# A change to a kernel

A Trainium2 kernel in Tile for eight cores. Each change is traced through the code before it is run; then its result is given, and at the end why.

## The inputs

From the reference program:

~~~python
D_MODEL = 1024
BATCH = 1
SEQ = 2048
DEPTH = 1
D_MIX = D_MODEL
HEAD_DIM = 64
N_Q_HEADS = 8
N_KV_HEADS = 2
Q_PER_KV = N_Q_HEADS // N_KV_HEADS
D_ATTN = N_Q_HEADS * HEAD_DIM
D_CONV = D_MIX - D_ATTN
CONV_WIDTH = 31
WINDOW = 128
BLOCK = 128
N_BUCKETS = 32
MAX_EXACT = N_BUCKETS // 2
MAX_DISTANCE = 128
D_FF = int(math.ceil(8 * D_MODEL / 3 / 256) * 256)
EPS = 1e-6
D_Q = N_Q_HEADS * HEAD_DIM
D_KV = N_KV_HEADS * HEAD_DIM
D_IN = D_Q + 2 * D_KV + 2 * D_CONV
kernel_name = "hymba_conformer_swa_sink_hybrid"
_drawn_inputs = setup_float32
def setup_float32(seed: int = 0) -> dict:
    key = jax.random.key(0)
    ks = jax.random.split(key, 20)
    f = jnp.float32
    nrm = lambda k, shp, sc: jax.random.normal(k, shp, f) * sc
    gain = lambda k, n: 1.0 + 0.05 * jax.random.normal(k, (n,), f)
    return {
        "x": jax.random.normal(ks[0], (BATCH, SEQ, D_MODEL), f),
        "mix_pre_g": gain(ks[1], D_MODEL),
        "mix_post_g": gain(ks[2], D_MODEL),
        "ffn_pre_g": gain(ks[3], D_MODEL),
        "ffn_post_g": gain(ks[4], D_MODEL),
        "w_in": nrm(ks[5], (D_MODEL, D_IN), D_MODEL ** -0.5),
        "conv_dw": nrm(ks[6], (CONV_WIDTH, D_CONV), CONV_WIDTH ** -0.5),
        "conv_dw_b": nrm(ks[7], (D_CONV,), 0.02),
        "conv_ln_g": gain(ks[8], D_CONV),
        "conv_ln_b": nrm(ks[9], (D_CONV,), 0.02),
        "w_conv_pw": nrm(ks[10], (D_CONV, D_CONV), D_CONV ** -0.5),
        "attn_sinks": nrm(ks[11], (N_Q_HEADS,), 0.5),
        "rel_bias": nrm(ks[12], (N_BUCKETS, N_Q_HEADS), 0.5),
        "w_out": nrm(ks[13], (D_MIX, D_MODEL), D_MIX ** -0.5),
        "w_gate": nrm(ks[14], (D_MODEL, D_FF), D_MODEL ** -0.5),
        "w_up": nrm(ks[15], (D_MODEL, D_FF), D_MODEL ** -0.5),
        "w_down": nrm(ks[16], (D_FF, D_MODEL), D_FF ** -0.5),
    }
def setup_float32(seed=0):
    import zlib
    import numpy as np
    out = dict(_drawn_inputs(seed))
    spreads = {}
    factors = {'conv_ln_b': 3.676, 'attn_sinks': 8.0}
    for name, (base, spread) in spreads.items():
        noise = np.random.default_rng([zlib.crc32(name.encode()), seed]).standard_normal(out[name].shape)
        drawn = base * np.exp(spread * noise) if base else spread * noise
        out[name] = __import__('jax').numpy.asarray(drawn.astype(out[name].dtype))
    for name, factor in factors.items():
        out[name] = (out[name] * factor).astype(out[name].dtype)
    return out
def setup_inputs():
    return {k: jnp.asarray(v).astype(jnp.bfloat16) for k, v in setup_float32(0).items()}
~~~

## The kernel

This version passes the check below.

~~~python
import math
import ml_dtypes
import numpy as np
import concourse.bass as bass
from concourse import mybir
from concourse.libnrt import PhysicalAddress, get_dma_mask_from_physical, logical_to_physical_core_id
BF = mybir.dt.bfloat16
F32 = mybir.dt.float32
ACTF = mybir.ActivationFunctionType
ALU = mybir.AluOpType
AX = mybir.AxisListType
ET = mybir.EngineType
P = 128
D = 1024
DFF = 2816
NJ = DFF // P
FA = 1920
EPS = 1e-6
NEG = -1e30
def input_shard_spec():
    return {}
def _bucket(d):
    if d < 16:
        return d
    v = 16 + int(math.log(d / 16) / math.log(128 / 16) * 16)
    return min(v, 31)
def _consts():
    bf = ml_dtypes.bfloat16
    c = np.zeros((P, 352), np.float32)
    c[:, 0:128] = np.eye(P)
    c[:, 128:256] = np.eye(P)[::-1]
    for p in range(P):
        c[p, 256 + p % 32] = 1.0
    for j in range(4):
        for m in range(8):
            c[4 * m + j, 288 + j * 8 + m] = 0.5
    e = np.zeros((33, 384), np.float32)
    for i in range(384):
        d = 255 - i
        if 0 <= d < 128:
            e[_bucket(d), i] = 1.0
        else:
            e[32, i] = 1.0
    f = np.zeros((8, P, 2), np.float32)
    f[1:, :, 0] = 1.0
    f[0, :, 1] = NEG
    return c.astype(bf), e.astype(bf), f
def kernel(tc, ins, outs):
    nc = tc.nc
    with nc.allow_non_contiguous_dma(reason="small parameter vectors"):
        with (
            tc.tile_pool(name="sb", bufs=1) as sb,
            tc.tile_pool(name="wk", bufs=2) as wk,
            tc.tile_pool(name="psum", bufs=1, space=bass.MemoryType.PSUM) as pp,
        ):
            _body(tc, nc, ins, outs[0], sb, wk, pp)
def _body(tc, nc, ins, out, sb, wk, pp):
    x = ins["x"]
    cst_np, e_np, f_np = _consts()
    cst_d = nc.inline_tensor(cst_np, name="cst_d")
    e_d = nc.inline_tensor(e_np, name="e_d")
    f_d = nc.inline_tensor(f_np, name="f_d")
    r_d = nc.dram_tensor("rline", (8, 384), BF)
    pid = nc.sync.partition_id()
    pe, ve, ac, po = nc.tensor, nc.vector, nc.scalar, nc.gpsimd
    def ps(shape, tag, dt=F32):
        return pp.tile(shape, dt, name="ps_" + tag, tag=tag, bufs={"A": 2, "B": 2, "S": 2, "T": 1, "C": 1}[tag])
    def tl(shape, name, dt=BF, tag=None):
        return sb.tile(shape, dt, name=name, tag=tag or name, bufs=1)
    win = tl([P, 8, 1792], "win", tag="big")
    wg = tl([P, 8, FA], "wg", tag="wgt")
    wu = tl([P, 8, FA], "wu")
    ar1 = tl([P, 8192], "ar1", tag="arena1")
    ar2 = tl([P, 8192], "ar2", tag="arena2")
    wo = tl([P, 8, D], "wo", tag="arena3")
    prob = ar1[:, 0:4096].rearrange("p (b h k) -> p b h k", b=2, h=8)
    hb1 = ar1[:, 4096:6144].rearrange("p (h k) -> p h k", h=8)
    hb0 = ar1[:, 6144:7168].rearrange("p (h k) -> p h k", h=8)
    xh = ar1[:, 7168:8192]
    wd = ar2[:, 0:4096].rearrange("p (m c) -> p m c", c=32)
    xT = ar2[:, 4096:7168].rearrange("p (c t) -> p c t", c=8)
    sq = ar2[:, 7168:8192].rearrange("p (c t) -> p c t", c=4)
    ar4 = tl([P, 7424], "ar4", tag="arena4")
    y = ar4[:, 0:1024].rearrange("p (c t) -> p c t", c=4)
    mixT = ar4[:, 1024:3072].rearrange("p (c t) -> p c t", c=8)
    wpw = ar4[:, 3072:5120].rearrange("p (c n) -> p c n", c=4)
    qT = ar4[:, 5120:6144].rearrange("p (g t) -> p g t", g=4)
    abw = ar4[:, 6144:6656].rearrange("p (a t) -> p a t", a=4)
    kT = ar4[:, 6656:7040]
    v = ar4[:, 7040:7424].rearrange("p (t d) -> p t d", t=3)
    ar5 = tl([P, 10496], "ar5", tag="arena5")
    xn2 = ar5[:, 0:2048].rearrange("p (b d) -> p b d", b=2)
    pt2 = ar5[:, 2048:4096].rearrange("p (b d) -> p b d", b=2)
    sh4 = ar5[:, 4096:8704].rearrange("p (b d) -> p b d", b=4)
    th2 = ar5[:, 8704:9280].rearrange("p (b d) -> p b d", b=2)
    hc2 = ar5[:, 9280:9856].rearrange("p (b d) -> p b d", b=2)
    abs_ = ar5[:, 9856:10368].rearrange("p (a t) -> p a t", a=2)
    wsc = ar5[:, 10368:10496]
    fin_a = tl([P, D], "fin_a")
    cst = tl([P, 352], "cst")
    ident, anti = cst[:, 0:128], cst[:, 128:256]
    xo = tl([P, 2, D], "xo")
    hnT = tl([P, 8, 256], "hnT")
    gpost = tl([P, 2, D], "gpost")
    gpre = tl([P, 2, 8], "gpre")
    nhalf = tl([P, 4], "nhalf", F32)
    ew = ar1[0:33, 512:896]
    rba = tl([33, 8], "rba")
    dwn = ar1[0:32, 896:1408]
    flg = tl([P, 2], "flg", F32)
    cvec = ar1[0:12, 1792:1920]
    snk = tl([P, 8], "snk")
    rsb = ar1[0:8, 1408:1792]
    win_d = ins["w_in"].rearrange("(p c) n -> p c n", c=8)
    wg_d = ins["w_gate"].rearrange("(p c) n -> p c n", c=8)
    wu_d = ins["w_up"].rearrange("(p c) n -> p c n", c=8)
    order = tc.manual_schedule(engines={ET.PE, ET.SP, ET.DVE, ET.Activation, ET.Pool})
    order.__enter__()
    ac.dma_start(out=win[:, 0:4, 512:768], in_=win_d[:, 0:4, 512:768])
    ac.dma_start(out=rba[0:32, :], in_=ins["rel_bias"][:, :])
    ac.dma_start(out=ew, in_=e_d[:, :])
    ac.dma_start(out=cst[:], in_=cst_d[:, :])
    ac.dma_start(out=gpre[:, 0, :], in_=ins["mix_pre_g"].rearrange("(p c) -> p c", c=8))
    nc.sync.dma_start(out=xo[:, 0, :], in_=x[0, bass.ds(pid * 256, 128), :])
    nc.sync.dma_start(out=xh, in_=x[0, bass.ds((pid * 256 + 1920) % 2048, 128), :])
    nc.sync.dma_start(out=xo[:, 1, :], in_=x[0, bass.ds(pid * 256 + 128, 128), :])
    nc.sync.dma_start(out=flg[:], in_=f_d[bass.ds(pid, 1), :, :].rearrange("a p f -> (a p) f"))
    nc.sync.dma_start(out=win[:, 4:8, 512:768], in_=win_d[:, 4:8, 512:768])
    zer = ar1[:, 0:512]
    ve.memset(zer, 0.0)
    ve.memset(dwn, 0.0)
    ve.memset(rba[32:33, :], NEG)
    ve.memset(nhalf[:], -0.5)
    po.dma_start(out=dwn[1:32, :], in_=ins["conv_dw"][:, :])
    for i, n in enumerate(["conv_dw_b", "conv_ln_g", "conv_ln_b"]):
        po.dma_start(out=cvec[4 * i : 4 * i + 4, :], in_=ins[n].rearrange("(c p) -> c p", p=P))
    po.dma_start(out=snk[:], in_=ins["attn_sinks"][:].unsqueeze(0).to_broadcast([P, 8]))
    po.dma_start(out=gpre[:, 1, :], in_=ins["ffn_pre_g"].rearrange("(p c) -> p c", c=8))
    def rstd(dst, s0, s1=None, eps=D * EPS):
        if s1 is None:
            po.tensor_scalar(dst, s0, D * EPS, None, ALU.add)
        else:
            po.tensor_scalar(dst, s1, s0, eps, ALU.add, ALU.add)
        po.tensor_tensor(dst, dst, nhalf[:, 0:1], ALU.pow)
    def warm(n, tag="B", src=None):
        wps = ps([P, 512], tag)
        for _ in range(n):
            w = zer if src is None else src
            pe.matmul(wps[:], lhsT=w[:, 0:128], rhs=w, start=True, stop=True)
    warm(5)
    rps = ps([8, 384], "C")
    pe.matmul(rps[:], lhsT=rba[:], rhs=ew, start=True, stop=True)
    ve.tensor_copy(rsb, rps[:])
    nc.sync.dma_start(out=r_d[:, :], in_=rsb)
    nc.sync.dma_start(out=win[:, :, 0:512], in_=win_d[:, :, 0:512])
    for lo in (0, 256):
        for base in (1280, 768):
            nc.sync.dma_start(
                out=win[:, :, base + lo : base + lo + 256], in_=win_d[:, :, base + lo : base + lo + 256]
            )
        if lo == 0:
            nc.sync.dma_start(out=hb1, in_=bass.AP(r_d, 0, [[1, P], [384, 8], [1, 256]]))
    nc.sync.dma_start(out=wo[0:64, 0:4, :], in_=ins["w_out"][0:256, :].rearrange("(g p) n -> p g n", p=64))
    nc.sync.dma_start(out=wo[64:128, 0:4, :], in_=ins["w_out"][256:512, :].rearrange("(g p) n -> p g n", p=64))
    nc.sync.dma_start(out=wpw, in_=ins["w_conv_pw"].rearrange("(c p) n -> p c n", p=P))
    nc.sync.dma_start(out=wo[:, 4:8, :], in_=ins["w_out"][512:1024, :].rearrange("(c p) n -> p c n", p=P))
    nc.sync.dma_start(out=gpost[:, 0, :], in_=ins["mix_post_g"][:].unsqueeze(0).to_broadcast([P, D]))
    for a, b in ((0, 640), (640, 1280), (1280, 1920)):
        nc.sync.dma_start(out=wg[:, :, a:b], in_=wg_d[:, :, a:b])
        nc.sync.dma_start(out=wu[:, :, a:b], in_=wu_d[:, :, a:b])
    nc.sync.dma_start(out=gpost[:, 1, :], in_=ins["ffn_post_g"][:].unsqueeze(0).to_broadcast([P, D]))
    warm(2)
    wsp = ps([P, 16, 8], "C")
    for g in range(16):
        for j in range(4):
            pe.matmul(
                wsp[32 * j : 32 * j + 32, g, :],
                lhsT=dwn[:, 32 * g : 32 * g + 32],
                rhs=cst[0:32, 288 + 8 * j : 296 + 8 * j],
                start=True, stop=True,
            )
    gpf = tl([P, 2, 8], "gpf", F32)
    cv = tl([P, 3, 4], "cv", F32)
    cvh = tl([P, 2, 4], "cvh", F32)
    nsnk = tl([P, 8], "nsnk", F32)
    def wd_part(c, eng=ve):
        eng.tensor_tensor(
            wd[:, 32 * c : 32 * c + 32, :],
            wsc[:, 32 * c : 32 * c + 32].unsqueeze(2).to_broadcast([P, 32, 32]),
            cst[:, 256:288].unsqueeze(1).to_broadcast([P, 32, 32]),
            ALU.mult,
        )
    def transpose8(xn, tags):
        tp = [ps([P, n, P], tag, BF) for n, tag in zip((5, 3), tags)]
        xnv = xn.rearrange("t (p c) -> t c p", c=8)
        for c in range(8):
            pe.transpose(tp[c // 5][:, c % 5, :], xnv[:, c, :], ident)
        return tp
    def scale_evac(dst, tp, gi):
        ve.tensor_tensor(
            dst[:, 0:5, :], tp[0][:], gpre[:, gi, 0:5].unsqueeze(2).to_broadcast([P, 5, P]), ALU.mult
        )
        for c in range(5, 8):
            ac.activation(dst[:, c, :], tp[1][:, c - 5, :], ACTF.Copy, scale=gpf[:, gi, c : c + 1])
    ssx = tl([P, 6], "ssx", F32)
    rsx = tl([P, 4], "rsx", F32)
    xsrc = [xh, xo[:, 0, :], xo[:, 1, :]]
    xns, tps = {}, {}
    def x_stat(t):
        junk = wk.tile([P, D], BF, name="junk", bufs=1)
        if t < 2:
            ac.activation(junk[:, 0:576], xsrc[t][:, 0:576], ACTF.Square, accum_out=ssx[:, t : t + 1])
            jk2 = wk.tile([P, 512], BF, name="tmp")
            ve.scalar_tensor_tensor(
                jk2[:, 0:448], xsrc[t][:, 576:D], 1.0, xsrc[t][:, 576:D], ALU.mult, ALU.mult,
                accum_out=ssx[:, 3 + t : 4 + t],
            )
            rstd(rsx[:, t : t + 1], ssx[:, t : t + 1], ssx[:, 3 + t : 4 + t])
        else:
            ac.activation(junk[:], xsrc[t], ACTF.Square, accum_out=ssx[:, t : t + 1])
            rstd(rsx[:, t : t + 1], ssx[:, t : t + 1])
    def x_scale(t):
        xns[t] = xn2[:, int(t == 0), :]
        if t == 0:
            ve.tensor_scalar(xns[t], xsrc[t], rsx[:, 0:1], flg[:, 0:1], ALU.mult, ALU.mult)
        else:
            ve.tensor_scalar(xns[t], xsrc[t], rsx[:, t : t + 1], None, ALU.mult)
    def x_evac(t):
        scale_evac(xT[:, :, t * P : (t + 1) * P], tps[t], 0)
    x_stat(1)
    ve.tensor_scalar(gpre[:, 0, :], gpre[:, 0, :], 32.0, None, ALU.mult)
    ve.tensor_copy(gpf[:, 0, :], gpre[:, 0, :])
    warm(3)
    x_stat(0)
    x_scale(1)
    tps[1] = transpose8(xns[1], "SS")
    cvp = ps([P, 12], "T", BF)
    pe.transpose(cvp[:], cvec, ident[0:12, 0:12])
    x_stat(2)
    x_scale(0)
    tps[0] = transpose8(xns[0], "AB")
    x_evac(1)
    x_evac(0)
    ac.copy(cv, cvp[:].rearrange("p (i c) -> p i c", i=3))
    ac.copy(wsc, wsp[:].rearrange("p a b -> p (a b)"))
    def v_tile(t, vp):
        for c in range(8):
            pe.matmul(vp, lhsT=xT[:, c, t * P : (t + 1) * P], rhs=win[:, c, 640:768], start=c == 0, stop=c == 7)
    def k_cols(t0, n, kp):
        for c in range(8):
            pe.matmul(kp, lhsT=win[:, c, 512:640], rhs=xT[:, c, t0 : t0 + n], start=c == 0, stop=c == 7)
    def q_tile(t, tag):
        qp = ps([P, 4, P], tag)
        for g in range(4):
            for c in range(8):
                for a in range(2):
                    pe.matmul(
                        qp[64 * a : 64 * a + 64, g, :],
                        lhsT=win[:, c, a * 256 + g * 64 : a * 256 + g * 64 + 64],
                        rhs=xT[:, c, (t + 1) * P : (t + 2) * P], start=c == 0, stop=c == 7,
                    )
        ac.mul(qT[:, :, t * P : (t + 1) * P], qp[:], 0.125)
    vp = ps([P, 2, P], "B")
    v_tile(1, vp[:, 1, :])
    v_tile(0, vp[:, 0, :])
    kp = ps([P, 256], "T")
    k_cols(0, 256, kp[:])
    ac.copy(v[:, 0:2, :], vp[:])
    ac.copy(kT[:, 0:256], kp[:])
    wd_part(0)
    q_tile(0, "A")
    x_scale(2)
    tps[2] = transpose8(xns[2], "AB")
    po.tensor_scalar(nsnk[:], snk[:], -1.0, None, ALU.mult)
    po.tensor_scalar(cvh[:], cv[:, 1:3, :], 0.5, None, ALU.mult)
    po.tensor_scalar(gpre[:, 1, :], gpre[:, 1, :], 32.0, None, ALU.mult)
    po.tensor_copy(gpf[:, 1, :], gpre[:, 1, :])
    wd_part(1)
    wd_part(2)
    wd_part(3, po)
    x_evac(2)
    def kv_b(kv, part):
        if part == 0:
            k_cols(256, P, kv[:, 0, :])
            return
        v_tile(2, kv[:, 1, :])
        ac.copy(kT[:, 256:384], kv[:, 0, :])
        ac.copy(v[:, 2, :], kv[:, 1, :])
    mx = tl([P, 2, 8], "mx", F32)
    nm = tl([P, 2, 8], "nm", F32)
    sm = tl([P, 2, 8], "sm", F32)
    es = tl([P, 2, 8], "es", F32)
    rd = tl([P, 2, 8], "rd", F32)
    spd = {}
    def s_mm(b, gp, tags="SS"):
        sps = spd[b, gp] = [ps([P, 2, 256], tag) for tag in tags]
        for a in range(2):
            h0 = a * 4 + gp * 2
            if b == 0:
                pe.matmul(sps[a][:, :, 0:128], lhsT=anti, rhs=hb0[:, h0 : h0 + 2, :],
                          start=True, stop=False, skip_group_check=True)
                pe.matmul(sps[a][:, :, 128:256], lhsT=anti, rhs=hb1[:, h0 : h0 + 2, 128:256],
                          start=False, stop=False, skip_group_check=True)
            else:
                pe.matmul(sps[a][:], lhsT=anti, rhs=hb1[:, h0 : h0 + 2, :],
                          start=True, stop=False, skip_group_check=True)
        for gi in range(2):
            for a in range(2):
                pe.matmul(
                    sps[a][:, gi, :],
                    lhsT=qT[64 * a : 64 * a + 64, gp * 2 + gi, b * P : (b + 1) * P],
                    rhs=kT[64 * a : 64 * a + 64, b * P : b * P + 256],
                    start=False, stop=gi == 1, skip_group_check=True,
                )
    def s_max(b, gp, a):
        hs = slice(a * 4 + gp * 2, a * 4 + gp * 2 + 2)
        ve.tensor_reduce(mx[:, b, hs], spd[b, gp][a][:], AX.X, ALU.max)
        ve.scalar_tensor_tensor(nm[:, b, hs], mx[:, b, hs], -1.0, nsnk[:, hs], ALU.mult, ALU.min)
    def s_exp(b, gp, a):
        for gi in range(2):
            h = a * 4 + gp * 2 + gi
            ac.activation(
                prob[:, b, h, :], spd[b, gp][a][:, gi, :], ACTF.Exp,
                bias=nm[:, b, h : h + 1], accum_out=sm[:, b, h : h + 1],
            )
    def norm_es(b):
        ve.tensor_tensor(es[:, b, :], nm[:, b, :], nsnk[:], ALU.subtract)
        ac.activation(es[:, b, :], es[:, b, :], ACTF.Exp)
    def norm_sum(b):
        ve.tensor_tensor(sm[:, b, :], sm[:, b, :], es[:, b, :], ALU.add)
        ve.reciprocal(rd[:, b, :], sm[:, b, :])
    def norm_p(b, hs, act=()):
        for h in hs:
            if h in act:
                ac.activation(prob[:, b, h, :], prob[:, b, h, :], ACTF.Copy, scale=rd[:, b, h : h + 1])
                continue
            ve.tensor_scalar(prob[:, b, h, :], prob[:, b, h, :], rd[:, b, h : h + 1], None, ALU.mult)
    yps, glus = {}, {}
    glu_cols = [(96, 160, 0, 157), (253, 131, 157, 128)]
    def glu(c, t):
        x0, n, _, _ = glu_cols[t]
        ap_ = ps([P, n], "A")
        gp_ = ps([P, n], "B")
        for k in range(8):
            pe.matmul(gp_[:], lhsT=win[:, k, 1280 + c * P : 1408 + c * P], rhs=xT[:, k, x0 : x0 + n], start=k == 0, stop=k == 7)
        for k in range(8):
            pe.matmul(ap_[:], lhsT=win[:, k, 768 + c * P : 896 + c * P], rhs=xT[:, k, x0 : x0 + n], start=k == 0, stop=k == 7)
        th = th2[:, c % 2, 0:n]
        ac.activation(th, gp_[:], ACTF.Tanh, scale=0.5)
        glus[c, t] = th, ap_
    def glu_m(c, t):
        n = glu_cols[t][1]
        th, ap_ = glus[c, t]
        ve.scalar_tensor_tensor(hc2[:, c % 2, 0:n], th, 1.0, ap_[:], ALU.add, ALU.mult)
    def glu_sh(c, t, on=None):
        _, n, s0, w = glu_cols[t]
        hc = hc2[:, c % 2, 0:n]
        sh = sh4[:, c, :].rearrange("p (g t) -> p g t", g=4)
        eng = [ve.tensor_copy] * 16
        on_pool = (2, 6, 10, 14) if c == 3 else (2, 4, 6, 10, 12, 14) if t == 0 or c else (0, 1, 2, 3, 4, 6, 8, 10, 11, 12, 13, 14)
        on_act = (9, 15) if t == 0 or c else ()
        for idx in on_pool:
            eng[idx] = po.tensor_copy
        for idx in on_act:
            eng[idx] = ac.copy
        for gg in range(4):
            for j in range(4):
                idx = gg * 4 + j
                if on is not None and (idx in on_pool) != (on == "pool"):
                    continue
                eng[idx](sh[32 * j : 32 * j + 32, gg, s0 : s0 + w], hc[32 * gg : 32 * gg + 32, j : j + w])
    def taps(c, t):
        sh = sh4[:, c, :].rearrange("p (g t) -> p g t", g=4)
        if c == 0:
            yps[t] = ps([P, 4, P], "CT"[t])
        for m in range(8):
            for gg in range(4):
                pe.matmul(
                    yps[t][32 * gg : 32 * gg + 32, c, :],
                    lhsT=wd[:, (4 * c + gg) * 8 + m, :],
                    rhs=sh[:, gg, 1 + 4 * m + t * P : 129 + 4 * m + t * P],
                    start=m == 0, stop=m == 7,
                )
    def taps_y(c, t):
        ac.activation(y[:, c, t * P : (t + 1) * P], yps[t][:, c, :], ACTF.Identity, bias=cv[:, 0, c : c + 1])
    def taps_sq(t, cs):
        ts = slice(t * P, (t + 1) * P)
        ve.tensor_tensor(sq[:, cs, ts], y[:, cs, ts], y[:, cs, ts], ALU.mult)
    ptd = {}
    trs = {}
    def trp(b, a, tag, evac=True):
        tp = ps([P, 2, 4, P], tag, BF)
        for hf in range(2):
            for g in range(4):
                pe.transpose(tp[:, hf, g, :], prob[:, b, a * 4 + g, hf * P : (hf + 1) * P], ident)
        pt = ptd[b, a] = pt2[:, a, :].rearrange("p (f g q) -> p f g q", f=2, g=4)
        trs[b, a] = pt, tp[:]
        if evac:
            ac.copy(pt, tp[:])
    ops = {}
    def pv(b, tag, evac=True):
        op = ops[b] = ps([P, 4, P], tag)
        for hf in range(2):
            for a in range(2):
                pe.matmul(
                    op[64 * a : 64 * a + 64].rearrange("p g q -> p (g q)"),
                    lhsT=v[:, b + hf, 64 * a : 64 * a + 64],
                    rhs=ptd[b, a][:, hf].rearrange("p g q -> p (g q)"),
                    start=hf == 0, stop=hf == 1,
                )
        if evac:
            pv_evac(b)
    def pv_evac(b):
        ve.tensor_copy(mixT[:, 0:4, b * P : (b + 1) * P], ops[b][:])
    mps = {}
    def wout_half(t, ks, ns=(0, 1)):
        if t not in mps:
            mps[t] = [ps([P, 512], "AB"[n]) for n in range(2)]
        for n in ns:
            for k in ks:
                pe.matmul(
                    mps[t][n][:], lhsT=mixT[:, k, t * P : (t + 1) * P], rhs=wo[:, k, n * 512 : (n + 1) * 512],
                    start=k == 0, stop=k == 7,
                )
    onec = tl([P, 1], "onec")
    ve.memset(onec[:], 1.0 / 512)
    abb, stp, abp = {}, {}, {}
    def ln_stats(t):
        stp[t] = ps([P, 2], "C")
        for i, src in enumerate((y, sq)):
            for c in range(4):
                pe.matmul(
                    stp[t][:, i : i + 1], lhsT=src[:, c, t * P : (t + 1) * P], rhs=onec[:], start=c == 0, stop=c == 3
                )
    def ln_a(t):
        st = wk.tile([P, 4], F32, name="st")
        ve.tensor_scalar(st[:, 0:1], stp[t][:, 0:1], -1.0, None, ALU.mult)
        ve.scalar_tensor_tensor(st[:, 2:3], st[:, 0:1], stp[t][:, 0:1], stp[t][:, 1:2], ALU.mult, ALU.add)
        po.tensor_scalar(st[:, 2:3], st[:, 2:3], 0.0, EPS, ALU.max, ALU.add)
        po.tensor_tensor(st[:, 3:4], st[:, 2:3], nhalf[:, 0:1], ALU.pow)
        abb[t] = st
    def ln_b(t):
        st = abb[t]
        rb = st[:, 3:4].to_broadcast([P, P])
        ve.tensor_copy(abw[:, 2 * t, :], rb)
        ve.tensor_tensor(abw[:, 2 * t + 1, :], rb, st[:, 0:1].to_broadcast([P, P]), ALU.mult)
    def ln_bcast(t):
        abp[t] = ps([P, 2, P], "C")
        for i in range(2):
            pe.matmul(abp[t][:, i, :], lhsT=abw[:, 2 * t + i, :], rhs=ident, start=True, stop=True)
    def ln_z(t):
        ts = slice(t * P, (t + 1) * P)
        ve.tensor_copy(abs_[:, :, ts], abp[t][:])
        ve.tensor_tensor(y[:, :, ts], y[:, :, ts], abs_[:, 0, ts].unsqueeze(1).to_broadcast([P, 4, P]), ALU.mult)
        ve.tensor_tensor(y[:, :, ts], y[:, :, ts], abs_[:, 1, ts].unsqueeze(1).to_broadcast([P, 4, P]), ALU.add)
    def ln_silu(t, cs=range(4)):
        ts = slice(t * P, (t + 1) * P)
        for c in cs:
            ac.activation(y[:, c, ts], y[:, c, ts], ACTF.Silu, bias=cv[:, 2, c : c + 1], scale=cv[:, 1, c : c + 1])
    th32 = ar2[:, 7168:8192].bitcast(F32).rearrange("p (c t) -> p c t", c=4)
    zz = ar1[:, 6144:6656].rearrange("p (c t) -> p c t", c=4)
    def ln_half(t):
        ts = slice(t * P, (t + 1) * P)
        for c in range(2):
            ac.activation(
                th32[:, c, :], y[:, c, ts], ACTF.Tanh, bias=cvh[:, 1, c : c + 1], scale=cvh[:, 0, c : c + 1]
            )
        for c in (2, 3, 0, 1):
            ve.tensor_scalar(zz[:, c, :], y[:, c, ts], cvh[:, 0, c : c + 1], cvh[:, 1, c : c + 1], ALU.mult, ALU.add)
        ac.activation(th32[:, 2:4, :], zz[:, 2:4, :], ACTF.Tanh)
    def ln_silu_t(t, c):
        ts = slice(t * P, (t + 1) * P)
        ve.scalar_tensor_tensor(y[:, c : c + 2, ts], th32[:, c : c + 2, :], 1.0, zz[:, c : c + 2, :], ALU.add, ALU.mult)
    def pointwise(t):
        ts = slice(t * P, (t + 1) * P)
        cp = ps([P, 4, P], "CS"[t])
        for k in range(4):
            for m in range(4):
                pe.matmul(
                    cp[:, m, :], lhsT=wpw[:, k, m * P : (m + 1) * P], rhs=y[:, k, ts],
                    start=k == 0 and m == 0, stop=k == 3, skip_group_check=True,
                )
        ve.tensor_copy(mixT[:, 4:8, ts], cp[:])
    sst, rst = {}, {}
    mgd = {}
    def mid_a(t):
        mp = mps[t]
        ss = sst[t] = wk.tile([P, 6], F32, name="ss")
        rs = rst[t] = wk.tile([P, 2], F32, name="rs")
        mg = mgd[t] = wk.tile([P, 2, 512], BF, name="mg", bufs=1)
        for n in range(2):
            junk = wk.tile([P, D], BF, name="junk", bufs=1)
            ac.activation(junk[:, 0:512], mp[n][:], ACTF.Square, scale=1.0 / 32, accum_out=ss[:, n : n + 1])
            ve.tensor_tensor(mg[:, n, :], mp[n][:], gpost[:, 0, n * 512 : (n + 1) * 512], ALU.mult)
        rstd(rs[:, 0:1], ss[:, 0:1], ss[:, 1:2], EPS)
    def mid_b(t, n):
        ss, rs = sst[t], rst[t]
        ns = slice(n * 512, (n + 1) * 512)
        ve.scalar_tensor_tensor(xo[:, t, ns], mgd[t][:, n, :], rs[:, 0:1], xo[:, t, ns], ALU.mult, ALU.add)
        junk = wk.tile([P, D], BF, name="junk", bufs=1)
        ac.activation(junk[:, 0:512], xo[:, t, ns], ACTF.Square, accum_out=ss[:, 3 + n : 4 + n])
    def mid_c(t):
        rstd(rst[t][:, 1:2], sst[t][:, 3:4], sst[t][:, 4:5])
    def mid_d(t):
        xns[t] = fin_a[:] if t else xn2[:, 0, :]
        ve.tensor_scalar(xns[t], xo[:, t, :], rst[t][:, 1:2], None, ALU.mult)
    def mid_tr(t):
        scale_evac(hnT[:, :, t * P : (t + 1) * P], transpose8(xns[t], "TA"[t == 0] + "CB"[t == 0]), 1)
    glu(0, 0)
    glu_m(0, 0)
    ve.tensor_scalar(hb0, hb1[:, :, 0:128], flg[:, 1:2], None, ALU.add)
    glu_sh(0, 0)
    glu(1, 0)
    s_mm(0, 0)
    taps(0, 0)
    glu_m(1, 0)
    glu_sh(1, 0)
    s_max(0, 0, 0)
    glu(2, 0)
    s_max(0, 0, 1)
    s_exp(0, 0, 0)
    taps_y(0, 0)
    s_exp(0, 0, 1)
    glu_m(2, 0)
    glu_sh(2, 0)
    s_mm(0, 1, "TS")
    taps(1, 0)
    taps_y(1, 0)
    s_max(0, 1, 0)
    s_max(0, 1, 1)
    s_exp(0, 1, 0)
    glu(3, 0)
    glu_m(3, 0)
    glu_sh(3, 0)
    taps(2, 0)
    taps_y(2, 0)
    s_exp(0, 1, 1)
    norm_es(0)
    taps_sq(0, slice(0, 3))
    glu(0, 1)
    norm_sum(0)
    taps(3, 0)
    taps_y(3, 0)
    taps_sq(0, slice(3, 4))
    norm_p(0, (0, 1, 4, 5), (0, 1, 4, 5))
    kv = ps([P, 2, P], "B")
    kv_b(kv, 0)
    ln_stats(0)
    kv_b(kv, 1)
    ln_a(0)
    norm_p(0, (2, 3, 6, 7))
    trp(0, 0, "T")
    ln_b(0)
    trp(0, 1, "S")
    ln_bcast(0)
    glu_m(0, 1)
    ln_z(0)
    ln_half(0)
    q_tile(1, "A")
    pv(0, "T", False)
    ln_silu_t(0, 0)
    ln_silu_t(0, 2)
    pv_evac(0)
    pointwise(0)
    s_mm(1, 0)
    wout_half(0, range(0, 4))
    s_max(1, 0, 0)
    s_max(1, 0, 1)
    s_exp(1, 0, 0)
    s_exp(1, 0, 1)
    s_mm(1, 1, "TS")
    glu_sh(0, 1)
    s_max(1, 1, 0)
    s_exp(1, 1, 0)
    s_max(1, 1, 1)
    wout_half(0, range(4, 8))
    mid_a(0)
    glu(1, 1)
    glu_m(1, 1)
    s_exp(1, 1, 1)
    norm_es(1)
    glu_sh(1, 1, "pool")
    taps(0, 1)
    glu(2, 1)
    mid_b(0, 0)
    mid_b(0, 1)
    glu(3, 1)
    glu_sh(1, 1, "rest")
    glu_m(2, 1)
    norm_sum(1)
    mid_c(0)
    taps(1, 1)
    norm_p(1, range(0, 4))
    warm(3, "S", gpost[:, 0, 0:512])
    mid_d(0)
    mid_tr(0)
    trp(1, 0, "S", False)
    sg0 = wk.tile([P, 256], BF, name="sg")
    ac.activation(sg0[:, 0:1], nhalf[:, 0:1], ACTF.Silu)
    glu_sh(2, 1)
    glu_m(3, 1)
    ve.tensor_copy(*trs[1, 0])
    wgub = tl([P, 8, 1792], "wgub", tag="big")
    for a, b in ((FA, 2432), (2432, DFF)):
        nc.sync.dma_start(out=wgub[:, :, a - FA : b - FA], in_=wg_d[:, :, a:b])
        nc.sync.dma_start(out=wgub[:, :, 896 + a - FA : 896 + b - FA], in_=wu_d[:, :, a:b])
    wdn_d = ins["w_down"].rearrange("(j p) n -> p j n", p=P)
    wdn = [tl([P, 8192], "wdn%d" % i, tag="arena%d" % (i + 1)) for i in range(3)]
    for i in range(3):
        n = 8 if i < 2 else 6
        nc.sync.dma_start(
            out=wdn[i][:, 0 : n * D].rearrange("p (j d) -> p j d", d=D), in_=wdn_d[:, 8 * i : 8 * i + n, :]
        )
    ff = tl([P, NJ, 256], "ff")
    def gate_up(j, t0, n, tag):
        if j * P < FA:
            wgs, wus = wg[:, :, j * P : (j + 1) * P], wu[:, :, j * P : (j + 1) * P]
        else:
            o = j * P - FA
            wgs, wus = wgub[:, :, o : o + P], wgub[:, :, 896 + o : 896 + o + P]
        gu = ps([P, 2, n], tag)
        for i, w in enumerate((wgs, wus)):
            for k in range(8):
                pe.matmul(gu[:, i, :], lhsT=w[:, k, :], rhs=hnT[:, k, t0 : t0 + n], start=k == 0, stop=k == 7)
        sg = wk.tile([P, 256], BF, name="sg")
        ac.activation(sg[:, 0:n], gu[:, 0, :], ACTF.Silu)
        ve.tensor_tensor(ff[:, j, t0 : t0 + n], sg[:, 0:n], gu[:, 1, :], ALU.mult)
    NS = 16
    after = {
        0: lambda: (glu_sh(3, 1), norm_p(1, range(4, 8))),
        1: lambda: (taps(2, 1), [taps_y(c, 1) for c in range(2)]),
        2: lambda: (trp(1, 1, "S"), taps(3, 1), [taps_y(c, 1) for c in range(2, 4)]),
        3: lambda: (pv(1, "S"), taps_sq(1, slice(0, 4))),
        5: lambda: (ln_stats(1), ln_a(1), wout_half(1, range(0, 4))),
        6: lambda: ln_b(1),
        7: lambda: (ln_bcast(1), ln_z(1)),
        8: lambda: ln_silu(1, (0,)),
        9: lambda: ln_silu(1, (1,)),
        10: lambda: ln_silu(1, (2,)),
        11: lambda: ln_silu(1, (3,)),
        13: lambda: pointwise(1),
        14: lambda: wout_half(1, range(4, 8)),
        15: lambda: mid_a(1),
        17: lambda: mid_b(1, 0),
        18: lambda: (mid_b(1, 1), mid_c(1)),
        20: lambda: mid_d(1),
    }
    for j in range(NJ):
        gate_up(j, 0, P, "SSAS"[j] if j < 4 else "S" if j < NS else "SAB"[j % 3])
        if j in after:
            after[j]()
        if j == 14:
            recv_at = tl([P, 7424], "recv_a", tag="arena4")
            recv_a = recv_at[:, 0 : 7 * D].rearrange("p (r d) -> p r d", r=7)
            ar5b = tl([P, 10496], "ar5b", tag="arena5")
            recv_b = ar5b[:, 0:8192].rearrange("p (r d) -> p r d", r=8)
        if 15 <= j:
            ve.memset(recv_a[:, j - 15, :], 0.0)
        if 18 <= j:
            for r in range(2 * (j - 18) + 1, min(2 * (j - 18) + 3, 8)):
                ve.memset(recv_b[:, r, :], 0.0)
    units = [(0, 64, 0), (64, 32, 512), (96, 32, 768)]
    xob = ar5b[:, 8192:9216]
    gpb = {64: ar5b[:, 9216:9728], 32: ar5b[:, 9728:9984]}
    psum_mask = {64: tl([P, P], "mask64", F32), 32: tl([P, P], "mask32", F32)}
    for m in (64, 32):
        w = 8 * m
        for q in range(P // m):
            qp = slice(m * q, m * q + m)
            nc.sync.dma_start(
                out=gpb[m][qp, :], in_=ins["ffn_post_g"][q * w : (q + 1) * w].unsqueeze(0).to_broadcast([m, w])
            )
            for t0, mm, off in units:
                if mm == m:
                    nc.sync.dma_start(out=xob[qp, off : off + w], in_=xo[t0 : t0 + m, 1, q * w : (q + 1) * w])
            for q2 in range(P // m):
                po.tensor_copy(psum_mask[m][qp, m * q2 : m * q2 + m], ident[qp, qp])
        po.tensor_scalar(gpb[m], gpb[m], 32.0, None, ALU.mult)
    po.tensor_scalar(gpost[:, 1, :], gpost[:, 1, :], 32.0, None, ALU.mult)
    def wdn_rhs(j, n, w=512):
        return wdn[j // 8][:, (j % 8) * D + n * w : (j % 8) * D + (n + 1) * w]
    dpa = []
    def down_a_mm():
        dpa.extend(ps([P, 512], "AB"[n]) for n in range(2))
        for n in range(2):
            if n == 1:
                mid_tr(1)
            for j in range(NJ):
                pe.matmul(dpa[n][:], lhsT=ff[:, j, 0:P], rhs=wdn_rhs(j, n), start=j == 0, stop=j == NJ - 1)
    def down_a():
        dp = dpa
        ss = wk.tile([P, 6], F32, name="ss")
        rs = wk.tile([P, 2], F32, name="rs")
        for n in range(2):
            junk = wk.tile([P, D], BF, name="junk", bufs=1)
            ac.activation(junk[:, 0:512], dp[n][:], ACTF.Square, accum_out=ss[:, n : n + 1])
        rstd(rs[:, 0:1], ss[:, 0:1], ss[:, 1:2])
        for n in range(2):
            ns = slice(n * 512, (n + 1) * 512)
            tmp = wk.tile([P, 512], BF, name="tmp")
            ve.scalar_tensor_tensor(tmp[:], dp[n][:], rs[:, 0:1], gpost[:, 1, ns], ALU.mult, ALU.mult)
            ve.tensor_tensor(fin_a[:, ns], tmp[:], xo[:, 0, ns], ALU.add)
    dps = {}
    def down_b_mm(u, js):
        t0, m, off = units[u]
        w = 8 * m
        if js[0] == 0:
            dps[u] = ps([P, w], "S")
        for j in js:
            for q in range(P // m):
                pe.matmul(
                    dps[u][m * q : m * q + m, :], lhsT=ff[:, j, P + t0 : P + t0 + m], rhs=wdn_rhs(j, q, w),
                    start=j == 0, stop=j == NJ - 1,
                )
    def down_b(u):
        t0, m, off = units[u]
        w = 8 * m
        dp = dps[u]
        ss = wk.tile([P, 6], F32, name="ss")
        rs = wk.tile([P, 2], F32, name="rs")
        junk = wk.tile([P, D], BF, name="junk", bufs=1)
        ac.activation(junk[:, 0:w], dp[:], ACTF.Square, accum_out=ss[:, 0:1])
        tmp = wk.tile([P, 512], BF, name="tmp")
        ve.tensor_tensor(tmp[:, 0:w], dp[:], gpb[m], ALU.mult)
        sp_ = ps([P, 1], "C")
        pe.matmul(sp_[:], lhsT=psum_mask[m][:], rhs=ss[:, 0:1], start=True, stop=True)
        ve.tensor_scalar(rs[:, 0:1], sp_[:], D * EPS, None, ALU.add)
        po.tensor_tensor(rs[:, 0:1], rs[:, 0:1], nhalf[:, 0:1], ALU.pow)
        ve.scalar_tensor_tensor(
            recv_b[:, 0, off : off + w], tmp[:, 0:w], rs[:, 0:1], xob[:, off : off + w], ALU.mult, ALU.add
        )
    def gather(cc, i, dst, src):
        for arm in tc.SwitchCoreId([ET.Pool], n=128):
            rank = arm.logical % 8
            root = logical_to_physical_core_id(arm.logical - rank, arm.node_id_4, trn_type="TRN2")
            if rank == 0:
                total = 0
                for r in range(1, 8):
                    peer = logical_to_physical_core_id(arm.logical + r, arm.node_id_4, trn_type="TRN2")
                    total += get_dma_mask_from_physical(peer, root).bit_count()
                if i == 0:
                    cc.wait_entry_barrier(synchronizes=[recv_a, recv_b[:, 1:8, :]])
                cc.wait_inc(cc.sems[i], total, acquire=[dst(slice(1, 8))])
            else:
                pa = PhysicalAddress.from_phys(root, node_id=arm.node_id_4)
                cc.remote_dma(
                    dst(rank), src, remote_sem=cc.sems[i], pid=pa.pnc, routing_id=pa.rid,
                    dma_engine_mask=get_dma_mask_from_physical(arm.pa.phys, root),
                )
    down_a_mm()
    gate_up(0, P, P, "S")
    down_a()
    order.__exit__(None, None, None)
    with (
        tc.manual_schedule(engines={ET.PE, ET.SP, ET.DVE, ET.Activation}),
        tc.collective(replica_groups=[list(range(8))], shared_outs=[recv_a, recv_b[:, 1:8, :]], sems=4) as cc,
    ):
        gather(cc, 0, lambda r: recv_a[:, r - 1 if isinstance(r, int) else slice(0, 7), :], fin_a[:])
        nc.sync.dma_start(out=out[0, 0:P, :], in_=fin_a[:])
        nc.sync.dma_start(
            out=out[0, 256:2048, :].rearrange("(r i p) d -> p r i d", i=2, p=P)[:, :, 0, :], in_=recv_a
        )
        for j in range(1, NJ):
            gate_up(j, P, P, "SSTC"[j] if j < 4 else "SAB"[j % 3])
        down_b_mm(0, range(NJ))
        for u in range(3):
            if u < 2:
                down_b_mm(u + 1, range(0, 8))
            down_b(u)
            if u < 2:
                down_b_mm(u + 1, range(8, NJ))
            t0, m, off = units[u]
            w = 8 * m
            gather(cc, 1 + u, lambda r: recv_b[:, r, off : off + w], recv_b[:, 0, off : off + w])
            for q in range(P // m):
                eng = nc.scalar if u == 2 and q % 2 else nc.sync
                eng.dma_start(
                    out=out[0, :, q * w : (q + 1) * w]
                    .rearrange("(r i p) d -> p r i d", p=m, i=256 // m)[:, :, (P + t0) // m, :],
                    in_=recv_b[m * q : m * q + m, :, off : off + w],
                )
~~~

## The check

Each version is built for the chip and then run in the instruction-level simulator with its race detector on. The run must end, and the outputs must be finite and agree with the reference within bounds. A version can fail by a data race, a semaphore race, a deadlock, NaN or inf, wrong values, a read of memory that it has not written, or a refusal by the build. The simulator fills memory that was never written with NaN and refuses most reads of bytes that still belong to an earlier tile. Tile gives a tile its slot at its first write; tiles of one tag take their slots in the order in which the code first writes them, while other ready work may be reordered; a deadlock over slots is found when the kernel is built. The race detector takes semaphore waits and drains, with what follows from them, as order. Queue order serves between TensorE's matmuls and transposes, except in the row-tile case below; on another engine it does not order a compute instruction's write after an earlier compute instruction's read, whatever the distance. It also counts as data races, when nothing orders them, two engines on one PSUM bank and 32-partition quadrant, reads included; two matmuls from different row tiles of one tiling mode into one bank and quadrant; and two Pool instructions in which different Q7 cores both read or both write the same 16 partitions, the cores being counted from each operand's start partition. A wait on an engine's compute instruction covers its earlier compute instructions. Most reads of SBUF or PSUM bytes last written under another tensor's name are refused, padding included.

## Change 1, to the kernel above

~~~diff
--- before.py
+++ after.py
@@ -471,7 +471,7 @@
     def ln_silu_t(t, c):
         ts = slice(t * P, (t + 1) * P)
         ve.scalar_tensor_tensor(y[:, c : c + 2, ts], th32[:, c : c + 2, :], 1.0, zz[:, c : c + 2, :], ALU.add, ALU.mult)
-    def pointwise(t):
+    def pointwise(t, evac=True):
         ts = slice(t * P, (t + 1) * P)
         cp = ps([P, 4, P], "CS"[t])
         for k in range(4):
@@ -480,9 +480,11 @@
                     cp[:, m, :], lhsT=wpw[:, k, m * P : (m + 1) * P], rhs=y[:, k, ts],
                     start=k == 0 and m == 0, stop=k == 3, skip_group_check=True,
                 )
-        ve.tensor_copy(mixT[:, 4:8, ts], cp[:])
+        pws[t] = mixT[:, 4:8, ts], cp[:]
+        if evac:
+            ve.tensor_copy(*pws[t])
     sst, rst = {}, {}
-    mgd = {}
+    mgd, pws = {}, {}
     def mid_a(t):
         mp = mps[t]
         ss = sst[t] = wk.tile([P, 6], F32, name="ss")
@@ -561,44 +563,44 @@
     ln_silu_t(0, 0)
     ln_silu_t(0, 2)
     pv_evac(0)
-    pointwise(0)
     s_mm(1, 0)
-    wout_half(0, range(0, 4))
+    pointwise(0, False)
+    s_mm(1, 1, "TB")
+    glu_sh(0, 1, "pool")
     s_max(1, 0, 0)
+    s_exp(1, 0, 0)
     s_max(1, 0, 1)
-    s_exp(1, 0, 0)
+    ve.tensor_copy(*pws[0])
     s_exp(1, 0, 1)
-    s_mm(1, 1, "TS")
-    glu_sh(0, 1)
     s_max(1, 1, 0)
     s_exp(1, 1, 0)
     s_max(1, 1, 1)
-    wout_half(0, range(4, 8))
+    s_exp(1, 1, 1)
+    norm_es(1)
+    wout_half(0, range(8))
+    glu_sh(0, 1, "rest")
     mid_a(0)
     glu(1, 1)
     glu_m(1, 1)
-    s_exp(1, 1, 1)
-    norm_es(1)
     glu_sh(1, 1, "pool")
     taps(0, 1)
-    glu(2, 1)
     mid_b(0, 0)
     mid_b(0, 1)
+    glu(2, 1)
     glu(3, 1)
+    norm_sum(1)
+    norm_p(1, range(0, 4))
+    mid_c(0)
+    glu_m(2, 1)
     glu_sh(1, 1, "rest")
-    glu_m(2, 1)
-    norm_sum(1)
-    mid_c(0)
-    taps(1, 1)
-    norm_p(1, range(0, 4))
-    warm(3, "S", gpost[:, 0, 0:512])
+    trp(1, 0, "S", False)
     mid_d(0)
-    mid_tr(0)
-    trp(1, 0, "S", False)
+    warm(2, "S", gpost[:, 0, 0:512])
     sg0 = wk.tile([P, 256], BF, name="sg")
     ac.activation(sg0[:, 0:1], nhalf[:, 0:1], ACTF.Silu)
+    mid_tr(0)
+    taps(1, 1)
     glu_sh(2, 1)
-    glu_m(3, 1)
     ve.tensor_copy(*trs[1, 0])
     wgub = tl([P, 8, 1792], "wgub", tag="big")
     for a, b in ((FA, 2432), (2432, DFF)):
@@ -627,7 +629,7 @@
         ve.tensor_tensor(ff[:, j, t0 : t0 + n], sg[:, 0:n], gu[:, 1, :], ALU.mult)
     NS = 16
     after = {
-        0: lambda: (glu_sh(3, 1), norm_p(1, range(4, 8))),
+        0: lambda: (glu_m(3, 1), glu_sh(3, 1), norm_p(1, range(4, 8))),
         1: lambda: (taps(2, 1), [taps_y(c, 1) for c in range(2)]),
         2: lambda: (trp(1, 1, "S"), taps(3, 1), [taps_y(c, 1) for c in range(2, 4)]),
         3: lambda: (pv(1, "S"), taps_sq(1, slice(0, 4))),
@@ -646,7 +648,7 @@
         20: lambda: mid_d(1),
     }
     for j in range(NJ):
-        gate_up(j, 0, P, "SSAS"[j] if j < 4 else "S" if j < NS else "SAB"[j % 3])
+        gate_up(j, 0, P, "SABS"[j] if j < 4 else "S" if j < NS else "SAB"[j % 3])
         if j in after:
             after[j]()
         if j == 14:
~~~

### Trace

1. The diff, hunk by hunk.
 - `pointwise(t, evac=True)`: stores `pws[t] = mixT[:, 4:8, ts], cp[:]`; the DVE copy becomes optional. `cp` is PSUM tag C (t=0) or S (t=1).
 - `mgd, pws = {}, {}`: a new dict.
 - Middle section: `pointwise(0, False)` moves after `s_mm(1, 0)`; `s_mm(1, 1, "TB")` replaces "TS"; `glu_sh(0, 1)` splits into "pool" and "rest"; `ve.tensor_copy(*pws[0])` appears; all block-1 exps and `norm_es(1)` move ahead of `wout_half(0, range(8))` (tags A, B).
 - Same hunk, later: `mid_b(0, *)` precedes `glu(2, 1)`; `norm_sum(1)`, `norm_p(1, 0..3)` and `mid_c(0)` precede `glu_m(2, 1)`; `trp(1, 0, "S", False)` precedes `mid_d(0)`; `warm` issues 2 matmuls; `mid_tr(0)` precedes `taps(1, 1)`; `glu_m(3, 1)` is removed.
 - `after[0]`: gains `glu_m(3, 1)`.
 - `gate_up` tags: j = 0..3 become S, A, B, S.

2. Name `pws`. The closure is defined above `mgd, pws = {}, {}`, but its first call, `pointwise(0, False)`, comes after that line runs. `pointwise(1)` in `after[13]` uses evac=True and copies at once. This closes.

3. Does `wout_half(0, range(8))` read `mixT` before it is written? Columns 0:4 come from `pv_evac(0)`, earlier on DVE. Columns 4:8 come from `ve.tensor_copy(*pws[0])`, placed after `s_max(1, 0, 1)` and before `wout_half`. Both have the same writer and tensor name as before. Its k loop runs 0..7 in one go, start at k=0, stop at k=7, each n in its own bank. Closed by that copy line.

4. The copy is late, so is tag C (one slot) blocked? The previous C tile is `abp[0]`, read by `ln_z(0)`, earlier. The next C tile is `ln_stats(1)` at `after[5]`, well after the copy. In `pointwise`, start is set only at k=0, m=0: it clears the whole bank's bits, and m=1..3 find clear bits and overwrite, as the Trainium skill states for PSUM. The bank has no other writer until the copy, so the sums survive.

5. `s_mm(1, 1, "TB")`: which slots? T previously holds `pv(0)`, read by `pv_evac(0)`, earlier on DVE. Recent B tiles in order are `glu(0,1)` gp_, `kv`, then this one; with two slots it takes that of `glu(0,1)` gp_, whose Tanh is earlier on ACT. The size is [P,2,256] F32 = 2 KiB, one bank. Row tiles a=0 and a=1 write different banks (T and B), so two row tiles do not meet in one bank. The next B tile is `mps[0][1]`, in `kv`'s slot, whose copies are earlier. Then `glu(1,1)` gp_ takes the slot of `s_mm(1,1)`'s second tile, whose last reader `s_exp(1, 1, 1)` is now before `wout_half`. In T, `taps(0, 1)` follows `s_exp(1, 1, 0)`. No reader lies behind its replacer.

6. Softmax order. `norm_es(1)` reads all eight `nm[:, 1]`: the pairs (1,0,0), (1,0,1), (1,1,0), (1,1,1) have all passed `s_max`. `norm_sum(1)` needs all `sm` columns and `es`, both earlier. `norm_p(1, range(0, 4))` follows `norm_sum`, and `trp(1, 0)` follows `norm_p`. Heads 4..7 are normalised in `after[0]`, and `trp(1, 1)` is in `after[2]`. Every value is written first.

7. `glu_sh(0, 1)` split. For c=0, t=1 the Pool set is 0,1,2,3,4,6,8,10..14; "rest" is 5,7,9,15 on DVE. The union is 0..15, each once. All read `hc2` slot 0 from `glu_m(0, 1)`; its next writer is `glu_m(2, 1)`, after both halves. `taps(0, 1)` follows both. Pool operands are 32 partitions from each start, so any one block is always served by the same two cores among these copies. Closed.

8. A slots around the deferred `glu_m(3, 1)`. Order: `mps[0][0]`, `glu(1,1)` ap_, `glu(2,1)` ap_, `glu(3,1)` ap_, `mid_tr(0)`, `gate_up(1)`.
 - `glu(2,1)` replaces `mps[0][0]`, read by `mid_a(0)`, earlier.
 - `glu(3,1)` replaces `glu(1,1)`, read by `glu_m(1, 1)`, earlier.
 - `mid_tr(0)` ("TA"[1] = A, "CB"[1] = B) replaces `glu(2,1)`, read by `glu_m(2, 1)`, now before it.
 - `gate_up(1)` takes the slot of `mid_tr(0)`'s A tile, whose evacuation is earlier; the reader of `glu(3,1)` sits in `after[0]`, run before j=1. On DVE that reader waits only for `gate_up(0)`'s product, whose matmuls precede `gate_up(1)` on PE. No cycle.

9. `glu_m(3, 1)` writes `hc2` slot 1 later. Its last readers are `glu_sh(1, 1, "rest")` and "pool", both earlier in code. `th2` slot 1, written by `glu(3, 1)`, gets no further writer before it is read; the older value was consumed by `glu_m(1, 1)`. `glu_sh(3, 1)` follows in the same tuple; `taps(3, 1)` is in `after[2]`.

10. S slots. Sequence: `s_mm(1,0)` two tiles, `trp(1,0)`, warm, `gate_up(0)`, `trp(1,1)`, `gate_up(3)`, `pv(1)`. `trp(1,0)` needs `s_exp(1, 0, 0)`; warm needs `s_exp(1, 0, 1)`; `gate_up(0)` takes warm's unread slot; `trp(1,1)` needs `ve.tensor_copy(*trs[1, 0])`, which stays before the loop. That copy sits behind `mid_tr(0)`'s evacuation and `glu_sh(2, 1)`, neither needing a later PE instruction. `trp(1,1)` takes the slot of `trp(1,0)`; `pv(1)` waits for `trp(1,1)`'s `ac.copy`. All earlier.

11. B for `gate_up(2)`: before it are `glu(3,1)` gp_ (Tanh done) and `mid_tr(0)`'s second tile, evacuated by ACT, so a slot comes free. `mps[1]` at `after[5]` finds A and B slots drained by `glu_m(3, 1)`, `gate_up(1)`, `gate_up(2)` or `mid_tr(0)`. T is held by `yps[1]` until `taps_y(3, 1)` in `after[2]`; its next user is `mid_tr(1)`, far later.

12. Norm path: `mid_b(0, n)` follows `mid_a(0)`, `mid_c(0)` reads `ss[3:5]` after both, and `mid_d(0)` follows `mid_c(0)`. `xn2[:, 0]` is a separate region from `pt2`, so `trp(1, 0)` is untouched. `warm` reads the loaded `gpost[:, 0]`. `wgub` reuses `win`'s slot, and its DMAs still follow `glu(3, 1)` in the code. No new SBUF tile is made.

13. Weighing. Every moved read keeps its writer ahead of it, and each PSUM slot's last reader precedes the next occupant in the fixed order of the engines. The riskiest new access is `gate_up(1)` in tag A, while one slot may still hold `glu(3,1)`; the other, from `mid_tr(0)`, is drained earlier, which closes it. The forecast is a pass, with some doubt left for the long reordering.

Verdict before the run: it passes the check (chance of passing: 86 in 100).

### Result

The version passed the check.

## Why change 1 passed

A near version deadlocked:

~~~text
concourse.bass_interp.DeadlockException: Deadlock detected!
Tile ps_A_1150 (needed by I-1152, InstMatmult from kernel.py::197) is waiting for a slot of tag 'A' of pool 'psum' (bufs=2); all of that tag's slots are held by ps_A_1079, ps_A_1098.
Tile wdn0_1219 (needed by I-1222, InstDMACopy from kernel.py::613) is waiting for a slot of tag 'arena1' of pool 'sb' (bufs=1); all of that tag's slots are held by ar1_108.
If the tiles on a line above must be live at the same time, raise bufs= for their tag or give some of them another tag.
Core 0, ins I-1153, InstMatmult from kernel.py::197 deadlocked waiting for instruction I-1152, InstMatmult from kernel.py::197 to start in instruction I-1153
[cut]
~~~

From that version to this one:

~~~diff
--- before.py
+++ after.py
@@ -592,4 +592,5 @@
     norm_p(1, range(0, 4))
     mid_c(0)
+    glu_m(2, 1)
     glu_sh(1, 1, "rest")
     trp(1, 0, "S", False)
@@ -600,5 +601,4 @@
     mid_tr(0)
     taps(1, 1)
-    glu_m(2, 1)
     glu_sh(2, 1)
     ve.tensor_copy(*trs[1, 0])
~~~

The place most easily broken is the A slot taken by `mid_tr(0)`. Tag A has two slots, from the code's `"A": 2`. In first-write order they pass through `mps[0][0]`, then the `ap_` tiles of `glu(1, 1)`, `glu(2, 1)` and `glu(3, 1)`, then the first transpose tile of `mid_tr(0)`, whose tags for t=0 are A and B. That transpose therefore needs the slot of `glu(2, 1)`, which is free only after `glu_m(2, 1)` reads `ap_` on DVE.

The `tc.manual_schedule` over PE and DVE keeps their written order. `scale_evac` also puts a DVE `tensor_tensor` inside `mid_tr(0)`. Here `glu_m(2, 1)` stands ahead of `glu_sh(1, 1, "rest")`, so the slot drains first.

The near version put it after `mid_tr(0)`: the transpose waits for the slot, DVE's evacuation waits for the transpose, and the freeing `glu_m(2, 1)` waits behind that evacuation. The message reports `ps_A_1150` waiting, with tag A held by `ps_A_1079` and `ps_A_1098`, by the slot order the `ap_` tiles of `glu(2, 1)` and `glu(3, 1)`. The `wdn0_1219` line likely follows: `ar1` still has later readers, stuck behind the stalled engines. `glu_m(3, 1)` may stay late because `gate_up(1)` takes the slot of `mid_tr(0)`'s tile, already evacuated.

The trace in hindsight. Step 8 decided it: its order of tiles, recounted, is right, and its third bullet is the point the near version breaks. One phrase there misleads and one is false. "now before it": `glu_m(2, 1)` also preceded `mid_tr(0)` before the change. "waits only for `gate_up(0)`'s product": `glu_m(3, 1)` also needs its Tanh result and its `ap_` tile, and must follow the `glu_sh(1, 1)` copies that read the same `hc2` half; all come earlier, so no cycle arises. Step 13 names `gate_up(1)` as the riskiest access; the near run instead shows `mid_tr(0)` over the `glu(2, 1)` tile. The result settles the doubt about the long reordering in the simulator; nothing was run on a chip.

To carry over. When PSUM consumers are moved under a fixed engine order, list the tag's tiles in first-write order. Check that each old tile's last reader stands, on its engine, ahead of any instruction that waits for the new tile.
